# A change to a kernel

A Trainium2 kernel in raw Bass. Each change is traced through the code before it is run; then its result is given, and at the end why.

## The inputs

From the reference program:

~~~python
D_MODEL = 1024
BATCH = 1
SEQ = 512
DEPTH = 1
DEC_BATCH = 8
DEC_SEQ = 4
PAST_LEN = 1024
PAGE_SIZE = 128
HEAD_DIM = 64
N_HEADS = (D_MODEL // 2) // HEAD_DIM
H_KV = 2
GROUP = N_HEADS // H_KV
CMP_BLOCK = 32
CMP_STRIDE = 16
CMP_HIDDEN = 2 * HEAD_DIM
SEL_BLOCK = 64
TOP_N = 16
WINDOW = 512
D_CONV = D_MODEL // 2
CONV_WIDTH = 3
D_FF = 128 * ((8 * D_MODEL // 3 + 127) // 128)
N_BUCKETS = 32
MAX_DISTANCE = 128
Q_BLOCK = 64
N_SUB = 3
EPS = 1e-6
NEG_INF = -1e9
FORCE_BONUS = 1e3
IN_SIZES = (N_HEADS * HEAD_DIM, 2 * H_KV * HEAD_DIM, 2 * H_KV * HEAD_DIM, 2 * H_KV * HEAD_DIM,
            3 * N_HEADS, D_CONV, D_CONV, D_CONV, 2 * D_MODEL)
IN_WIDTH = sum(IN_SIZES)
kernel_name = "nsa_shortconv_macaron_adaln_step"
_drawn_inputs = setup_inputs
def setup_inputs(seed: int = 0) -> dict:
    key = jax.random.key(seed)
    ks = iter(jax.random.split(key, 32))
    nrm = lambda shape, scale: jax.random.normal(next(ks), shape, jnp.float32) * scale
    n_pages = PAST_LEN // PAGE_SIZE
    n_used = DEC_BATCH * n_pages
    n_phys = n_used + max(1, n_used // 4)
    win_buf = min(WINDOW, PAST_LEN)
    kv_row = (2, H_KV, HEAD_DIM)
    inputs = {
        "x_prompt": nrm((BATCH, SEQ, D_MODEL), 1.0),
        "x_sample": nrm((DEC_BATCH, DEC_SEQ, D_MODEL), 1.0),
        "cache_kv_cmp": nrm((DEPTH, n_phys, PAGE_SIZE) + kv_row, 1.0),
        "cache_kv_sel": nrm((DEPTH, n_phys, PAGE_SIZE) + kv_row, 1.0),
        "state_kv_win": nrm((DEPTH, DEC_BATCH, win_buf) + kv_row, 1.0),
        "state_conv": nrm((DEPTH, DEC_BATCH, CONV_WIDTH - 1, D_CONV), 1.0),
        "page_table": jax.random.permutation(next(ks), n_phys)[:n_used].reshape(DEC_BATCH, n_pages).astype(jnp.int32),
        "c_prompt": nrm((BATCH, D_MODEL), 1.0),
        "c_sample": nrm((DEC_BATCH, D_MODEL), 1.0),
        "w_ada": nrm((DEPTH, D_MODEL, N_SUB * 3 * D_MODEL), 0.5 * D_MODEL ** -0.5),
        "b_ada": nrm((DEPTH, N_SUB * 3 * D_MODEL), 0.02),
        "g_norm": 1.0 + nrm((DEPTH, N_SUB, D_MODEL), 0.05),
        "w_ffn1_gu": nrm((DEPTH, D_MODEL, 2 * D_FF), D_MODEL ** -0.5),
        "w_ffn1_down": nrm((DEPTH, D_FF, D_MODEL), D_FF ** -0.5),
        "w_ffn2_gu": nrm((DEPTH, D_MODEL, 2 * D_FF), D_MODEL ** -0.5),
        "w_ffn2_down": nrm((DEPTH, D_FF, D_MODEL), D_FF ** -0.5),
        "w_in": nrm((DEPTH, D_MODEL, IN_WIDTH), D_MODEL ** -0.5),
        "w_cmp1": nrm((DEPTH, 2, CMP_BLOCK, HEAD_DIM, CMP_HIDDEN), (CMP_BLOCK * HEAD_DIM) ** -0.5),
        "w_cmp2": nrm((DEPTH, 2, CMP_HIDDEN, HEAD_DIM), CMP_HIDDEN ** -0.5),
        "pe_cmp": nrm((DEPTH, 2, CMP_BLOCK, HEAD_DIM), 0.1),
        "w_conv": nrm((DEPTH, CONV_WIDTH, D_CONV), CONV_WIDTH ** -0.5),
        "w_nsa_out": nrm((DEPTH, N_HEADS * HEAD_DIM, D_MODEL), (N_HEADS * HEAD_DIM) ** -0.5),
        "w_conv_out": nrm((DEPTH, D_CONV, D_MODEL), D_CONV ** -0.5),
        "w_out": nrm((DEPTH, D_MODEL, D_MODEL), D_MODEL ** -0.5),
        "rel_bias": nrm((N_BUCKETS, N_HEADS), 0.5),
        "g_final": 1.0 + nrm((D_MODEL,), 0.05),
    }
    return inputs
def setup_inputs(seed=0):
    import zlib
    import numpy as np
    out = dict(_drawn_inputs(seed))
    spreads = {}
    factors = {'cache_kv_cmp': 7.028, 'cache_kv_sel': 8.0, 'pe_cmp': 8.0, 'rel_bias': 5.191}
    for name, (base, spread) in spreads.items():
        noise = np.random.default_rng([zlib.crc32(name.encode()), seed]).standard_normal(out[name].shape)
        drawn = base * np.exp(spread * noise) if base else spread * noise
        out[name] = __import__('jax').numpy.asarray(drawn.astype(out[name].dtype))
    for name, factor in factors.items():
        out[name] = (out[name] * factor).astype(out[name].dtype)
    return out
~~~

## The kernel

This version passes the check below. Parts that the changes do not touch are left out, as marked.

~~~python
from contextlib import ExitStack
import numpy as np
import concourse.bass as bass
from concourse import mybir
F32 = mybir.dt.float32
F32R = mybir.dt.float32r
I32 = mybir.dt.int32
ALU = mybir.AluOpType
ACT = mybir.ActivationFunctionType
AX = mybir.AxisListType
P = 128
D = 1024
# ... lines 13 to 21 left out
PAST, PAGE = 1024, 128
NPG = PAST // PAGE
# ... lines 24 to 46 left out
STEPS = NPAIR - PLAIN
# ... lines 48 to 94 left out
def build(nc, d):
    with ExitStack() as ctx:
        def sb(stack, name, shape, dt=F32):
            return stack.enter_context(nc.sbuf_tensor(name, shape, dt))
        def sem(name):
            return ctx.enter_context(nc.semaphore(name))
# ... lines 101 to 148 left out
        ptab = sb(ctx, "ptab", [1, NB * NPG], I32)
# ... lines 150 to 155 left out
        ch_1 = sb(s0, "ch_1", [P, 2 * NPG, 8, 2, 2, 8])
# ... lines 157 to 159 left out
        next_2 = sb(s0, "next_2", [P, 2 * NPG, 8, 2, 2, 4])
# ... lines 161 to 166 left out
        ch_0 = sb(s0, "ch_0", [P, 2 * NPG, 8, 2, 2, 8])
# ... lines 168 to 175 left out
        next_3 = sb(s1, "next_3", [P, 2 * NPG, 8, 2, 2, 4])
        sb(s1, "in_use_c", [P, 5568])
        next_1 = sb(s1, "next_1", [P, 2 * NPG, 8, 2, 2, 4])
# ... lines 179 to 233 left out
        kv = sb(sc0, "kv", [P, 4, NPG + 4, P])
# ... lines 235 to 284 left out
        def cache_rows(t):
            return ch_0 if t % 2 else ch_1
        def next_rows(t):
            return (next_2, next_1, next_2, next_3)[t]
# ... lines 289 to 332 left out
            if j == A22:
                e.wait_ge(whole, ug + 2 * (PLAIN + i) + 2)
            else:
                done = ORDER[:ORDER.index((i, j)) + 1]
                e.wait_ge(part, 6 * STEPS * n + sum(x != A22 for _, x in done))
        def wait_used(e, ug, n, i, j):
            if j == S4:
                e.wait_ge(unit_used, ug + 2 * (PLAIN + i) + 2)
            else:
                done = ORDER[:ORDER.index((i, j)) + 1]
                e.wait_ge(st_used, 6 * STEPS * n + sum(x != S4 for _, x in done))
        def mB(m):
            return mB_last[:, :] if m == KD - 1 else mB_first[:, m, :]
        def f(ap):
            return ap.bitcast(F32)
        STEPS_AT = (((0, 1, 4), (2, 3), (5, 6, 7)), ((0, 1), (2, 3, 4), (5, 6, 7)))
        LAST_PAGES_AT = (2, 3, 5, 6)
        consts_in = sem("consts_in")
        vec_in = sem("vec_in")
        comp_in = sem("comp_in")
        comp1_in = sem("comp1_in")
        w2_in = sem("w2_in")
# ... lines 355 to 360 stand in the diff
        toep_out = sem("toep_out")
        x_in = [sem(f"x_in{half}") for half in range(2)]
        x_sq = sem("x_sq")
        x_sum = sem("x_sum")
        cond_in = sem("cond_in")
        ada_in = [sem(f"ada_in{i}") for i in range(ADAS)]
        ada_tile_in = [sem(f"ada_tile_in{k}") for k in range(KD)]
        ada_used = sem("ada_used")
        f_ready = sem("f_ready")
        f_copied = sem("f_copied")
        flip_ready = sem("flip_ready")
        flip_copied = sem("flip_copied")
        csil_zero = sem("csil_zero")
        csil_ready = sem("csil_ready")
        part_copied = sem("part_copied")
        ada_turned = sem("ada_turned")
        ada_copied = sem("ada_copied")
        mods_ready = sem("mods_ready")
        cond4_in = sem("cond4_in")
        csil4_zero = sem("csil4_zero")
        csil4_ready = sem("csil4_ready")
        pad_zero = sem("pad_zero")
# ... lines 383 to 386 left out
        pre_ready = sem("pre_ready")
        hid_ready = sem("hid_ready")
        w1_summed = sem("w1_summed")
        next_made = sem("next_made")
        folded = sem("folded")
# ... lines 392 to 505 left out
        JOBS = [(i, br, rp) for i in (0, 3, 2, 1) for br in range(3) for rp in range(2)]
# ... lines 507 to 537 left out
            n = nkeys(*JOBS[j][:2])
            c = 256 * (s // 2) if short(j) else 0
            return PS[:, score_slot(j, s) % 3, c:c + n]
        def toep_cols(i, br):
            c = 384 - P * i
            return slice(c + 31, c + 32 + 16 * (8 * i + 6), 16) if br == 0 else slice(c, 512)
        @block.sync
        def _(sp_):
            e = sp_
            page_regs = [e.alloc_register(f"page{j}") for j in range(NPG)]
            e.dma_start(ptab[:, :], d["ptab"]).then_inc(ptab_in, 16)
            e.dma_start(w1_0[:, :, :], d["w1"][:, 0]).then_inc(comp_in, 16)
            def ada_rows(g, k):
                if g < ADA_LAST:
                    return d["w_ada"][4 * g:4 * g + 4, :, k, :].rearrange("l p n -> p l n")
                return d["w_ada_t"][:, :, P * k:P * k + P].rearrange("n p m -> p n m")
            def first_raw(u):
                e.dma_start(raw[:, u, :, :].rearrange("p k m -> p (k m)"), d["w_gu1"][u]).then_inc(raw_in[u], 16)
            e.wait_ge(ptab_in, 16)
            def pages(t, starts=(0, NPG)):
                for j0 in starts:
                    e.load(page_regs, ptab[0:1, 16 * t + j0:16 * t + j0 + NPG])
                    for j in range(NPG):
# ... lines 561 to 567 stand in the diff
                    e.wait_ge(flip_ready, NH)
                if x >= ADAS:
                    e.wait_ge(ada_used, KD + x - ADAS + 1)
                e.dma_start(ada[:, x % ADAS, :].rearrange("p (l n) -> p l n", l=4), ada_rows(g, k)
                            ).then_inc(ada_in[x % ADAS], 16)
            pages(0, (0,))
            e.dma_start(w1_1[:, :, :], d["w1"][:, 1]).then_inc(comp1_in, 16)
            pages(1)
            e.wait_ge(f_copied, 4)
# ... lines 577 to 586 stand in the diff
            for hd in range(NH):
                e.dma_start(hank[:, hd, :], bass.AP(tensor=d["F"].tensor, offset=hd * (LA + LW) + 516,
                                                    ap=[[1, P], [1, 512]])).then_inc(hank_in, 16)
            def load(u, src, more=0):
                s = u % RAWS
                n = src.shape[-1] // P
                if u >= RAWS:
                    e.wait_ge(lo_ready, u - RAWS + 1 + more)
                e.dma_start(raw[:, s, 0:n, :].rearrange("p k m -> p (k m)"), src).then_inc(raw_in[s], 16)
            def row(ap, i):
                return ap[bass.ds(i, 1)].rearrange("o p n -> (o p) n")
            def ffn_loads(w_gu, w_dn, ug, ud):
                for u in range(4):
                    load(ug + u, w_gu[u])
                with e.Fori(0, KF // 2 - 1) as i:
                    for j in range(4):
                        load(ug + 4 + j, row(w_gu, 4 * i + 4 + j), 4 * i)
                for j, (k0, n) in enumerate(DOWN_K):
                    load(ud + j, w_dn[0][:, k0 * P:(k0 + n) * P])
                with e.Fori(1, KD) as m:
                    for j, (k0, n) in enumerate(DOWN_K):
                        load(ud + j, row(w_dn, m)[:, k0 * P:(k0 + n) * P], 4 * m)
# ... lines 609 to 637 left out
            def cached_window(hb, v):
                for b in range(4):
                    e.dma_start(kv[:, b, NPG:NPG + 4, :], d["win_tiles"][v, 4 * hb + b]).then_inc(kv_in[0], 16)
            def cached_pages(hb, v, part, rows=range(4)):
                for b in rows:
                    j0 = (4 * hb + b) * NPG + 4 * part
                    e.load(page_regs[0:4], ptab[0:1, j0:j0 + 4])
# ... lines 645 to 739 left out
        def _(e):
# ... lines 741 to 747 left out
            def add_taps(p):
                e.wait_ge(taps_copied, p)
                e.tensor_tensor(taps[:, 0:2, :], taps[:, 0:2, :], taps[:, 2:3, :].broadcast_to([P, 2, P]), ALU.add
                                ).then_inc(taps_added, 1)
# ... lines 752 to 773 left out
                    s3 = smod[:, k % 4, :].rearrange("p (b q) -> p b q", b=NB)
                    gain = mods[:, 24 * n + 8 + k, 1:NMOD].unsqueeze(2).broadcast_to([P, NB, SQ])
                    shift = mods[:, 24 * n + k, 1:NMOD].unsqueeze(2).broadcast_to([P, NB, SQ])
                    e.wait_ge(nt_ready, c + 1)
                    e.tensor_tensor(s3, t3, gain, ALU.mult).then_inc(ns_part, 1)
                    e.wait_ge(ns_part, c + 1)
                    e.tensor_tensor(t3, s3, shift, ALU.add).then_inc(ns_mod, 1)
            for n in range(4):
                if n == 2:
                    for m in range(KD):
                        e.wait_ge(gate_free, m + 1)
                        e.wait_ge(psum_free, O_CO + m + 1)
                        e.tensor_tensor(sgB[:, m % 2, :], sgB[:, m % 2, :], mB(m), ALU.mult).then_inc(gated, 1)
                        e.wait_ge(gated, m + 1)
                        e.tensor_tensor(mB(m), mB(m), sgB[:, m % 2, :], ALU.add).then_inc(mb_ready, 1)
                    e.wait_ge(mb_ready, KD)
                    e.wait_ge(p_pv, TR0[-1])
                    e.memset(csil4[:, :, :], 0.0).then_inc(csil4_zero, 1)
                    for m in range(KD - 2):
                        e.wait_ge(psum_free, O_NSA + m + 1)
                        e.tensor_tensor(work(m), work(m), mB(m), ALU.add).then_inc(m_ready, 1)
                if n > 0:
# ... lines 796 to 804 stand in the diff
                    modulate_samples(n)
                if n == 0:
                    for p in range(6, 8):
                        add_taps(p)
                if n == 1:
                    e.wait_ge(psum_free, O_WIN + 22)
                    e.tensor_copy(conv_st[:, 0:CONV_S].rearrange("p (c b q) -> p c b q", c=KC, b=NB),
                                  fulls[:, :, :, 2:2 + SQ]).then_inc(conv_packed, 1)
                    e.tensor_copy(conv_st[:, CONV_S:CONV_END].rearrange("p (c j) -> p c j", c=KC),
                                  fullp[:, :, TP:TP + 2]).then_inc(conv_packed, 1)
        @block.scalar
        def _(e):
            e.dma_start(cs[:, :, :], d["cT"]).then_inc(cond_in, 16)
            e.dma_start(oneh[:, :], d["oneh"]).then_inc(bias_in, 16)
            e.dma_start(relx[:, :], d["relx"]).then_inc(bias_in, 16)
            def ada0_load(k):
                if k >= ADA_RING:
                    e.wait_ge(ada_used, k - ADA_RING + 1)
                e.dma_start(ada0[:, k % ADA_RING, :, :], d["w_ada"][0:4, :, k, :].rearrange("l p n -> p l n")
                            ).then_inc(ada_tile_in[k], 16)
            page_regs_a = [e.alloc_register(f"page_a{j}") for j in range(NPG)]
            e.wait_ge(ptab_in, 16)
            e.load(page_regs_a, ptab[0:1, NPG:2 * NPG])
            for j in range(NPG):
                r = e.snap(page_regs_a[j], min_val=0, max_val=NPHYS - 1)
                e.dma_start(cache_rows(0)[:, NPG + j].rearrange("p a b c n -> p (a b c n)"),
# ... lines 831 to 837 left out
            def cache_hidden(p):
                t, c = divmod(p, 2)
                if p == 0:
                    e.wait_ge(pe_copied, 1)
                elif t:
                    e.wait_ge(cmp_ready, t)
                e.wait_ge(pre_ready, p + 1)
                if p == 0:
                    pre = PS[:, 4, 1:257].rearrange("p (g b n) -> p g b n", g=2, b=2)
                    for g in range(2):
                        ins = e.activation(hid[:, c, g, :, 0:NC], pre[:, g, :, 0:NC],
                                           ACT.Gelu_apprx_tanh, bias=peb[:, c:c + 1])
                    ins.then_inc(hid_ready, 1)
                    return
                e.wait_ge(hid_ready, p)
                e.activation(taps[:, :, :].rearrange("p s n -> p (s n)"), PS[:, 4 + p % 2, 0:3 * P], ACT.Copy
                             ).then_inc(taps_copied, 1)
                e.wait_ge(taps_added, p)
                for odd in range(2):
                    n = 32 - odd
                    ins = e.activation(hid[:, c, :, :, odd:odd + 2 * n - 1:2].rearrange("p g b n -> p (g b) n"),
                                       taps[:, odd, :].rearrange("p (x n) -> p x n", x=4)[:, :, 0:n],
                                       ACT.Gelu_apprx_tanh, bias=peb[:, c:c + 1])
                ins.then_inc(hid_ready, 1)
# ... lines 862 to 937 left out
            def gate_units(ug, ud, og, n):
# ... lines 939 to 959 left out
                for i in range(1, STEPS):
                    f = PLAIN + i
                    last = i == STEPS - 1
# ... lines 963 to 974 left out
                    if not last:
                        hi(ug, n, i + 1, A11)
                    hi(ug, n, i, A22)
                    if last:
                        hidden_hi(16, og)
                    copied(n, i, S3, U3)
                    hi(ug, n, i, S4)
                wait_used(e, ug, n, STEPS - 1, A12)
                e.wait_ge(raw_in[ud % RAWS], 16 * (ud // RAWS + 1))
                e.activation(wh[:, ud % SPLITS, 0:unit_k(ud), :], raw[:, ud % RAWS, 0:unit_k(ud), :], ACT.Copy
                             ).then_inc(hi_ready, 1)
                first_silu(n, STEPS - 1)
                for fi in (17, 18, 19):
                    hidden_hi(fi, og)
                second_silu(n, STEPS - 1)
                split(ud + 1)
                hidden_hi(20, og)
                hidden_hi(21, og)
            def down(ud):
                with e.Fori(0, KD - 1) as m:
                    for j in range(4):
                        split(ud + j + 2, 4 * m)
                for u in range(ud + 4 * KD - 2, ud + 4 * KD + 2):
                    if u < U_END:
                        split(u)
            def down1():
# ... lines 1001 to 1021 stand in the diff
            cache_hidden(5)
            split(0)
            split(1)
            norm(0)
            cache_hidden(6)
            cache_hidden(7)
            split_first(U_GU1 + 2)
            gate_units(U_GU1, U_DN1, O_GU1, 0)
            down1()
            norm(1, uh2)
            def s_turned(hb, k):
                if (k, hb) == (6, 1):
                    e.wait_ge(v_used, 1)
                for q in (2 * (k - 6), 2 * (k - 6) + 1):
                    e.wait_ge(s_work, S_ITEMS * hb + 5 + q + 1)
                    bank = PS[:, turned_bank(q), :].rearrange("p (a r) -> p a r", a=4)
                    if q < 3:
                        e.activation(pT[:, 4 * q:4 * q + 4, :], bank, ACT.Copy).then_inc(s_free, 1)
                    else:
                        e.activation(pT[0:TS, 12:14, :], bank[0:TS, 0:2, :], ACT.Copy)
                        e.activation(pT[0:NC, 14, :], bank[0:NC, 2, :], ACT.Copy).then_inc(s_free, 1)
            def s_exps(hb, j):
# ... lines 1044 to 1089 left out
            def last_pages(b):
                if b == 0:
                    e.wait_ge(s_work, S_ITEMS + 4)
                j0 = (4 + b) * NPG + 4
                e.load(page_regs_a[0:4], ptab[0:1, j0:j0 + 4])
# ... lines 1095 to 1190 left out
        def _(e):
# ... lines 1192 to 1212 left out
                    PS[:, turn_bank(g), 0:n * P].rearrange("p (t q c) -> p q t c", t=n, q=4)[:, :, :, 0:NMOD],
                    vec[:, V_BADA + a:V_BADA + b].rearrange("p (q t) -> p q t", q=4).unsqueeze(3).broadcast_to(
                        [P, 4, n, NMOD]), ALU.add).then_inc(ada_copied, 1)
            def gain(n):
                at_n = mods[:, 24 * n + 8:24 * n + 16, :]
                return e.scalar_tensor_tensor(
                    out=at_n, in0=at_n, scalar=1.0,
                    in1=vec[:, V_G + 8 * n:V_G + 8 * n + 8].unsqueeze(2).broadcast_to([P, KD, NMOD]),
                    op0=ALU.add, op1=ALU.mult)
            def half_gate(n):
                at_n = mods[:, 24 * n + 16:24 * n + 24, :]
                return e.tensor_scalar(at_n, at_n, 0.5, None, ALU.mult)
            def turn_bias(hd):
                e.wait_ge(flip_ready, hd + 1)
                e.tensor_copy(toep[:, hd, :], PS[:, FLIP_BANK[hd % 2], :]).then_inc(flip_copied, 1)
            def cache_keys(t):
                e.wait_ge(cmp_ready, t + 1)
                e.tensor_copy(kcT[:, 2 * t:2 * t + 2, :], PS[:, CMP_BANK, 0:2 * NC].rearrange("p (b n) -> p b n", b=2))
                e.tensor_copy(vc[:, 2 * t:2 * t + 2, :], PS[0:NC, CMP_BANK, P:3 * P].rearrange("p (b f) -> p b f", b=2)
                              ).then_inc(cmp_copied, 1)
            def position_bias():
                e.wait_ge(pe_part, 1)
# ... lines 1235 to 1265 stand in the diff
                e.wait_ge(hi_ready, u + 1 + more)
                e.tensor_tensor(wl[:, u % SPLITS, 0:n, :], raw[:, u % RAWS, 0:n, :], f(wh[:, u % SPLITS, 0:n, :]),
                                ALU.subtract).then_inc(lo_ready, 1)
            def lo_first(u):
                p, n = PAIRS.index(u - 2), unit_k(u) // 2
                e.wait_ge(hi_half, p + 1)
                e.tensor_tensor(wl[:, u % SPLITS, 0:n, :], raw[:, u % RAWS, 0:n, :], f(wh[:, u % SPLITS, 0:n, :]),
                                ALU.subtract).then_inc(lo_half, 1)
            def lo_second(u):
                n = unit_k(u) // 2
                e.wait_ge(hi_ready, u + 1)
                e.tensor_tensor(wl[:, u % SPLITS, n:2 * n, :], raw[:, u % RAWS, n:2 * n, :],
                                f(wh[:, u % SPLITS, n:2 * n, :]), ALU.subtract).then_inc(lo_ready, 1)
            def inv_root(n):
                e.wait_ge(ssum_ready, n + 1)
                e.tensor_scalar(root5[:, 0:5], PS[:, sum_bank(n), 0:5], 1.0 / D, EPS, ALU.mult, ALU.add
                                ).then_inc(ms_ready, 1)
                e.wait_ge(root_ready, n + 1)
                e.reciprocal(root5[:, 0:5], root5[:, 0:5]).then_inc(rinv_ready, 1)
                e.wait_ge(rinv_ready, n + 1)
                e.tensor_tensor(rinv[:, 0:3 * P].rearrange("p (t q) -> p t q", t=3),
                                ident.unsqueeze(1).broadcast_to([P, 3, P]),
                                root5[:, 0:3].unsqueeze(2).broadcast_to([P, 3, P]), ALU.mult).then_inc(diag_ready, 1)
                e.tensor_scalar(rinv[:, 3 * P:TP], ident, root5[:, 3:4], None, ALU.mult)
                e.tensor_scalar(rinv[:, TP:T], ident[:, P - TS:P], root5[:, 4:5], None, ALU.mult
                                ).then_inc(diag_ready, 1)
                if n:
                    e.wait_ge(spread_ready, 2 * n + 1)
            def norm(n, hi=None, low=None):
                def scaled(k):
                    if k == 0:
                        e.tensor_tensor(normed(n, k)[:, 0:HT], h[:, k, 0:HT], rinv_psum(n)[:, 0, :], ALU.mult)
                        e.wait_ge(spread_ready, 2 * n + 2)
                        e.tensor_tensor(normed(n, k)[:, HT:T], h[:, k, HT:T], rinv_psum(n)[:, 1, :], ALU.mult
                                        ).then_inc(nt_ready, 1)
# ... lines 1301 to 1316 stand in the diff
                    keep_part(0)
                    add_bias(0)
                    e.wait_ge(ada_copied, 1)
                    gain(0).then_inc(mods_ready, 1)
                for k in range(KD):
                    if n and k + 3 < KD:
                        if n == 1 and k:
                            e.wait_ge(u_lo, 8 * n + k)
                        scaled(k + 3)
                    e.wait_ge(u_hi, 8 * n + k + 1)
                    if n == 1:
                        e.tensor_tensor(low[:, k, :], work(k), f(hi[:, k, :]), ALU.subtract).then_inc(u_lo, 1)
                    else:
                        e.tensor_tensor(x_rounded(k, 1), halves(normed(n, k)), f(x_rounded(k, 0)), ALU.subtract
                                        ).then_inc(u_lo, 1)
                if n == 0:
                    cache_keys(2)
                lo_first((U_GU1, U_WIN, U_GU2)[n] + 2)
                e.wait_ge(u_lo, 8 * n + KD)
            def residual(m, more, gate, slot, of, n):
                at = slice(m, m + 1) if isinstance(more, int) else bass.ds(more + m, 1)
                gat = slice(gate + m, gate + m + 1) if isinstance(more, int) else bass.ds(more + m + gate, 1)
# ... lines 1339 to 1353 left out
            def st_low(ug, n, i, j):
                q = ORDER.index((i, j))
                wait_split(e, st_hi, hi_ready, ug, n, i, j)
                ins = e.tensor_tensor(half_slot(wl, ug, q), operand(ug, i, j), f(half_slot(wh, ug, q)), ALU.subtract)
# ... lines 1358 to 1361 left out
            def weight_sum(ug, n, i, j):
# ... lines 1363 to 1365 left out
                in0, in1, op = {S1: (v[:, 0:4], v[:, 4:8], ALU.add), S2: (S[:, 0], g[:, 0:4], ALU.subtract),
                                S3: (g[:, 0:4], v[:, 0:4], ALU.subtract), S4: (g[:, 4:8], S[:, 1], ALU.subtract)}[j]
# ... lines 1368 to 1374 left out
            def token_sum(n, nn, name):
# ... lines 1376 to 1385 left out
                e.tensor_tensor(Xf[:, SETS[name], 1], in0, in1, ALU.subtract).then_inc(t_made, 1)
            def token_lo(n, name):
# ... lines 1388 to 1390 left out
                e.tensor_tensor(X[:, SETS[name], 1], Xf[:, SETS[name], 1], f(X[:, SETS[name], 0]), ALU.subtract
                                ).then_inc(t_lo, 1)
            def hidden_lo(fi, n):
                e.wait_ge(hid_hi, KF * n + fi + 1)
                e.tensor_tensor(hl[:, fi, :], hx[:, fi, :], f(hidden(fi)), ALU.subtract).then_inc(hid_lo, 1)
            def first_layer(u):
# ... lines 1397 to 1399 left out
                g, x = divmod(u - ADA_UNIT + 1, KD)
                if x == 0 and 1 <= g < ADA_GROUPS:
                    keep_part(g)
                g, x = divmod(u - TURN_UNIT, KD)
                if x == 0 and 0 <= g < ADA_GROUPS - 1:
                    add_bias(g + 1)
            def gate_units(ug, ud, og, n, nn):
# ... lines 1407 to 1472 left out
                for i in range(1, STEPS):
                    f = PLAIN + i
                    last = i == STEPS - 1
# ... lines 1476 to 1489 left out
                    if not last:
# ... lines 1491 to 1501 left out
                    if not last:
                        weight_sum(ug, n, i + 1, S1)
                    st_low(ug, n, i, A22)
                    if last:
                        hidden_lo(15, n)
                    c22(i)
                    if not last:
# ... lines 1509 to 1520 left out
                    hidden_lo(fi, n)
                if n == 0:
                    e.wait_ge(mods_ready, 2)
            def down1():
                for u in range(4 * KD):
                    if u < 4 * KD - 1:
                        lo(U_DN1 + u + 2)
                    if u % 4 == 3:
                        e.wait_ge(unit_used, U_DN1 + u + 1)
                        residual(u // 4, 0, 16, u // 4 % 2, O_DN1, 0)
                lo(U_DN1 + 4 * KD + 1)
            def down(ud, od, gate, n):
                with e.Fori(0, KD // 2 - 1) as i:
                    for m in range(2):
                        for j in range(4):
                            lo(ud + 4 * m + j + 2, 8 * i)
                        e.wait_ge(unit_used, ud + 4 * m + 4 + 8 * i)
                        residual(m, 2 * i, gate, m, od, n)
                for m in range(KD - 2, KD):
                    for j in range(3 if m == KD - 1 else 4):
                        if ud + 4 * m + j + 2 < U_END:
                            lo(ud + 4 * m + j + 2)
                    e.wait_ge(unit_used, ud + 4 * m + 4)
# ... lines 1544 to 1552 stand in the diff
                e.wait_ge(x_sq, k - 3)
                e.wait_ge(x_sum, k - 5)
                e.tensor_tensor(rinv[:, :], rinv[:, :], normed(0, k), ALU.add).then_inc(x_sum if k == 6 else sq_last, 1)
            e.wait_ge(vec_in, 16)
            e.wait_ge(consts_in, 16)
            norm(0)
            gate_units(U_GU1, U_DN1, O_GU1, 0, 0)
            down1()
            norm(1, uh2, ul2)
            keep_part(ADA_MID)
            e.memset(fullp[:, :, 0:2], 0.0).then_inc(conv_set, 1)
            def sample_queries():
                chain(e.memset(qb[:, :, :, :, :], 0.0))
                for g in range(2):
                    for q in range(SQ):
                        ins = e.tensor_copy(
                            qb[64 * g:64 * g + 64, :, :, 4 * g:4 * g + 4, SQ - 1 - q].rearrange("p a b r -> p (a b) r"),
                            qT[64 * g:64 * g + 64, :, TP:T].rearrange("p r (b q) -> p q b r", q=SQ)[:, q])
                ins.then_inc(qb_ready, 1)
            def s_item(hb, w):
                e.wait_ge(s_work, S_ITEMS * hb + w + 1)
            def s_read(hb, w, ins):
                ins.then_inc(s_free, 1)
# ... lines 1576 to 1641 left out
            def s_output(hb):
                e.wait_ge(so_hi, hb + 1)
                for g in range(2):
                    for q in range(SQ):
                        ins = e.tensor_tensor(sample_o(ol, g, hb, q), sample_psum(g, hb, q),
                                              f(sample_o(oh, g, hb, q)), ALU.subtract)
# ... lines 1648 to 1667 left out
            for n in range(23):
# ... lines 1669 to 1677 left out
                else:
                    ct, what = divmod(n - 11, 3)
# ... lines 1680 to 1726 left out
                if n >= 11:
                    ct, what = divmod(n - 11, 3)
# ... lines 1729 to 1731 left out
                    elif what == 2:
                        e.wait_ge(y_hi, ct + 1)
                        e.tensor_tensor(yl[:, ct, :], tmp[:, 1, :], f(yh[:, ct, :]), ALU.subtract).then_inc(y_lo, 1)
# ... lines 1735 to 1777 left out
            def p_output(j):
                i = JOBS[j][0]
                e.wait_ge(po_hi, outputs(j))
                e.tensor_tensor(ol[:, :, P * i:P * i + P], prompt_psum(), f(oh[:, :, P * i:P * i + P]), ALU.subtract
# ... lines 1782 to 1798 left out
            def merged_lo(m):
                e.wait_ge(m_hi, m + 1)
                e.tensor_tensor(ml[:, m, :], work(m), f(mh[:, m, :]), ALU.subtract).then_inc(m_lo, 1)
# ... lines 1802 to 1841 left out
        def _(e):
# ... lines 1843 to 1845 left out
                a, b = 512 * c, min(512 * c + 512, LA + LW)
                if c >= 2:
                    e.wait_ge(f_copied, c - 1)
                mm(PS[0:NH, 2 + c % 2, 0:b - a], relx[:, :], oneh[:, a:b], start=True, stop=True).then_inc(f_ready, 1)
            def position_bias():
                e.wait_ge(comp1_in, 16)
                e.wait_ge(pad_zero, 1)
                e.wait_ge(vec_in, 16)
                for c in range(2):
                    for kt in range(16):
                        q = kt % 4
                        ins = mm(PS[32 * q:32 * q + 32, PE_BANK, P * c:P * c + P],
                                 vec[:, V_PE + 16 * c + kt:V_PE + 16 * c + kt + 32], (w1_0, w1_1)[c][:, kt, :],
                                 start=kt < 4, stop=kt >= 12, skip_group_check=True)
                ins.then_inc(pe_part, 1)
            def position_total():
                e.wait_ge(pe_kept, 1)
                for c in range(2):
                    ins = mm(PS[:, PE_BANK, 2 * P + c:2 * P + c + 1], part0[:, P * c:P * c + P], cst[:, C_SUM:C_SUM + 1],
                             start=True, stop=True)
                ins.then_inc(pe_ready, 1)
            def compress(p, products=range(24)):
# ... lines 1868 to 1874 stand in the diff
                for x in products:
                    kind, lp = divmod(x, 8)
                    rows = cache_rows(t)[:, :, lp, c, :, :]
                    w, moving, slot = ((w1_sum[:, c, lp, :], rows[:, :, :, 1:8:2], 2),
                                       (w1[:, lp, :], rows[:, :, :, 0:8:2], 0),
                                       (w1[:, 8 + lp, :], next_rows(t)[:, :, lp, c, :, :], 1))[kind]
                    ins = mm(PS[:, 4 + p % 2, P * slot:P * slot + P].rearrange("p (g j n) -> p g j n", g=2, n=4),
                             w, moving.rearrange("p j g n -> p g j n"),
                             start=(x == 0), stop=(x == 23), skip_group_check=True)
                if products[-1] == 23:
                    ins.then_inc(pre_ready, 1)
            def compress_first():
                e.wait_ge(comp_in, 16)
                for b in range(2):
                    js = slice(NPG * b, NPG * b + NPG)
                    if b == 0:
                        e.wait_ge(ch_in[0], 16 * NPG)
                    else:
                        e.wait_ge(ch_second_in, 16 * NPG)
                    for x in range(16):
                        m, lp = divmod(x, 8)
                        ins = mm(PS[:, 4, 1 - m:257 - m].rearrange("p (g j n) -> p g j n", g=2, n=8)[:, :, js],
                                 w1_0[:, 8 * m + lp, :],
                                 cache_rows(0)[:, js, lp, 0, :, :].rearrange("p j g n -> p g j n"),
                                 start=(x == 0), stop=(x == 15), skip_group_check=True)
                ins.then_inc(pre_ready, 1)
            def compressed(t):
                e.wait_ge(w2_in, 16)
                e.wait_ge(hid_ready, 2 * t + 2)
                if t:
                    e.wait_ge(cmp_copied, t)
                else:
                    e.wait_ge(pe_copied, 1)
                for g in range(2):
                    mm(PS[64 * g:64 * g + 64, CMP_BANK, 0:2 * NC].rearrange("p (b n) -> p b n", b=2), w2[:, 0, :],
                       hid[:, 0, g, :, 0:NC], start=True, stop=True)
                for b in range(2):
                    for g in range(2):
                        c0 = P + b * P + 64 * g
                        ins = mm(PS[0:NC, CMP_BANK, c0:c0 + HD], hid[:, 1, g, b, 0:NC], w2[:, 1, :], start=True, stop=True)
                ins.then_inc(cmp_ready, 1)
            def ada_step(x):
                g, k = divmod(x, KD)
# ... lines 1918 to 1960 left out
            def unit(u, slot, xh, xl, k0, first, last, more=0, ready=None):
# ... lines 1962 to 1968 left out
                for k in range(n):
# ... lines 1970 to 1973 left out
                    for w, x in ((wh, xh), (wh, xl), (wl, xh)):
                        for a in range(2):
                            ins = mm(o[:, a, :], w[:, u % SPLITS, k, :], x(k0 + k, a),
                                     start=(first and k == 0 and w is wh and x is xh),
                                     stop=(last and k == n - 1 and w is wl))
# ... lines 1979 to 2050 left out
            def first_layer(u):
# ... lines 2052 to 2058 left out
                g, x = divmod(u - TURN_UNIT, KD)
                if x == 0 and 0 <= g < ADA_GROUPS - 1:
                    ada_turn(g + 1)
            def gate_units(ug, og, n, nn):
# ... lines 2063 to 2072 left out
                if n == 0:
                    compressed(3)
# ... lines 2075 to 2113 left out
                        first_layer(2 * f + 1)
                late_passes(STEPS - 1)
            def down1():
                for m in range(KD):
                    e.wait_ge(psum_free, O_DN1 + m - 1 if m else O_DN1 - 2)
                    for j, (k0, nk) in enumerate(DOWN_K):
                        u = 4 * m + j
                        unit(U_DN1 + u, m % 2, hidden_half, tiles(hl), k0, j == 0, j == 3, 0, (hid_lo, 0) if m == 0 else None)
            def down(ud, od, n):
                def tile(m, i=0, ready=None):
                    e.wait_ge(psum_free, od + m - 1 + 2 * i if m else od - 2)
                    for j, (k0, nk) in enumerate(DOWN_K):
                        unit(ud + 4 * m + j, m % 2, hidden_half, tiles(hl), k0, j == 0, j == 3, 8 * i, ready)
                tile(0, 0, (hid_lo, KF * n))
                tile(1)
                with e.Fori(0, KD // 2 - 1) as i:
                    tile(2, i)
                    tile(3, i)
            compress_first()
            position_bias()
            compress(1, range(0, 6))
            e.wait_ge(csil_ready, 1)
# ... lines 2136 to 2152 stand in the diff
            ada_step(5)
            compress(6, range(0, 12))
            ada_step(6)
            ada_step(7)
            compress(6, range(12, 18))
            ada_turn(0)
            compress(6, range(18, 24))
            compressed(2)
            compress(7)
            gate_units(U_GU1, O_GU1, 0, 0)
            down1()
            norm_sum(1)
            norm_spread(1)
            for k in STEPS_AT[0][2]:
                ada_step(ADA_MID * KD + k)
            def s_step(hb, k):
                q_all = qb[:, hb].rearrange("p b h q -> p (b h q)")
                bank = PS[:, S_BANK, :]
                base = S_ITEMS * hb
                if k == 0:
                    if hb:
                        e.wait_ge(so_lo, 1)
# ... lines 2175 to 2179 left out
                    for b in range(4):
                        rows = slice(32 * b, 32 * b + 32)
                        ins = mm(PS[rows, S_BANK, 2 * TS:2 * TS + NC], q_all[:, rows], kcT[:, 4 * hb + b, :],
                                 start=True, stop=True)
                    ins.then_inc(s_work, 1)
                elif k <= 3:
                    x0 = {1: NPG, 2: 0, 3: 4}[k]
                    e.wait_ge(s_free, base if (hb, k) == (1, 3) else base + k)
                    e.wait_ge(kv_in[k - 1], KV_IN[k - 1] * (2 * hb + 1))
                    for b in range(4):
                        rows = slice(32 * b, 32 * b + 32)
                        ins = mm(PS[rows, PREP_BANK if (hb, k) == (1, 3) else S_BANK, :], q_all[:, rows],
# ... lines 2192 to 2208 left out
                elif k == 8:
# ... lines 2210 to 2215 left out
                    for x in range(13):
                        for b in range(4):
                            rows = slice(32 * b, 32 * b + 32)
                            p_x, v_x = (pT[:, x, rows], kv[:, b, x, :]) if x < 12 else \
                                (pT[0:NC, 14, rows], vc[:, 4 * hb + b, :])
                            ins = mm(PS[rows, S_BANK, 0:P], p_x, v_x, start=False, stop=(x == 12),
# ... lines 2222 to 2290 left out
            def fill(n):
                for _ in range(n):
                    x, k = divmod(chunk[0], KD)
# ... lines 2294 to 2307 left out
            def p_score(j, s):
# ... lines 2309 to 2311 left out
                rows = slice(64 * g, 64 * g + 64)
                keys = kcp[rows, 0:n] if br == 0 else kT[rows, br, 0:n]
# ... lines 2314 to 2316 left out
                mm(score_psum(j, s), qT[rows, r, P * i:P * i + P], keys, start=True, stop=True).then_inc(p_scores, 1)
# ... lines 2318 to 2355 left out
            for j in range(len(JOBS)):
# ... lines 2357 to 2360 left out
                for part_, n in enumerate(fills(j)):
# ... lines 2362 to 2364 left out
                    last = j == len(JOBS) - 1
                    fill(n // 2 if last else n)
# ... lines 2367 to 2370 left out
                    if last:
# ... lines 2372 to 2495 left out
~~~

## The check

Each version is built for the chip and then run in the instruction-level simulator with its race detector on. The run must end, and the outputs must be finite and agree with the reference within bounds. A version can fail by a data race, a semaphore race, a deadlock, NaN or inf, wrong values, a read of memory that it has not written, or a refusal by the build. The simulator fills memory that was never written with NaN and refuses most reads of bytes that still belong to an earlier tile. The race detector takes semaphore waits and drains, with what follows from them, as order. Queue order serves between TensorE's matmuls and transposes, except in the row-tile case below; on another engine it does not order a compute instruction's write after an earlier compute instruction's read, whatever the distance. It also counts as data races, when nothing orders them, two engines on one PSUM bank and 32-partition quadrant, reads included; two matmuls from different row tiles of one tiling mode into one bank and quadrant; and two Pool instructions in which different Q7 cores both read or both write the same 16 partitions, the cores being counted from each operand's start partition. A wait on an engine's compute instruction covers its earlier compute instructions. Most reads of SBUF or PSUM bytes last written under another tensor's name are refused, padding included.

## Change 1, to the kernel above

~~~diff
--- before.py
+++ after.py
@@ -355,6 +355,7 @@
         ptab_in = sem("ptab_in")
         ch_in = [sem(f"ch_in{i}") for i in range(2)]
         ch_second_in = sem("ch_second_in")
+        ch_third_in = sem("ch_third_in")
         bias_in = sem("bias_in")
         bias_out = sem("bias_out")
         hank_in = sem("hank_in")
@@ -561,7 +562,7 @@
                         r = e.snap(page_regs[j], min_val=0, max_val=NPHYS - 1)
                         e.dma_start(cache_rows(t)[:, j0 + j].rearrange("p a b c n -> p (a b c n)"),
                                     d["cmp_pages"][bass.ds(r, 1)].rearrange("o p n -> (o p) n")
-                                    ).then_inc(ch_in[t % 2], 16)
+                                    ).then_inc(ch_third_in if (t, j0) == (1, 0) else ch_in[t % 2], 16)
             def ada_load(x):
                 g, k = divmod(KD + x, KD)
                 if x == 0:
@@ -577,10 +578,10 @@
             e.dma_start(d["F"], Fsb[:, :]).then_inc(bias_out, 16)
             e.wait_ge(pre_ready, 2)
             pages(2)
+            e.wait_ge(pre_ready, 4)
+            pages(3)
             first_raw(0)
             first_raw(1)
-            e.wait_ge(pre_ready, 4)
-            pages(3)
             first_raw(2)
             first_raw(3)
             e.wait_ge(bias_out, 16)
@@ -796,9 +797,10 @@
                     e.wait_ge(ssum_ready, n)
                 else:
                     weight_sums()
+                    add_taps(1)
                 sum_squares(n)
                 if n == 0:
-                    for p in range(1, 6):
+                    for p in range(2, 6):
                         add_taps(p)
                 if n < 3:
                     e.wait_ge(mods_ready, n + 1)
@@ -1001,21 +1003,22 @@
                 for u in range(4 * KD):
                     split(U_DN1 + u + 2)
             e.wait_ge(ch_second_in, 16 * NPG)
+            e.wait_ge(ch_third_in, 16 * NPG)
             for half in range(2):
                 ks = slice(4 * half, 4 * half + 4)
                 e.dma_start(h[:, ks, :], d["xT"][:, ks, :]).then_inc(x_in[half], 16)
             for k in range(4):
                 ada0_load(k)
             cache_hidden(0)
+            cache_hidden(1)
             e.wait_ge(x_in[1], 16)
             for k in range(4, KD):
                 e.activation(normed(0, k), h[:, k, :], ACT.Square).then_inc(x_sq, 1)
-            cache_hidden(1)
             ada0_load(4)
             cache_hidden(2)
+            cache_hidden(3)
             ada0_load(5)
             root(0)
-            cache_hidden(3)
             ada0_load(6)
             ada0_load(7)
             cache_hidden(4)
@@ -1235,31 +1238,28 @@
                 e.tensor_copy(part0[:, 0:2 * P], PS[:, PE_BANK, 0:2 * P]).then_inc(pe_kept, 1)
                 e.wait_ge(pe_ready, 1)
                 e.tensor_copy(peb[:, :], PS[:, PE_BANK, 2 * P:2 * P + 2]).then_inc(pe_copied, 1)
-            def fold(t):
+            def fold(p):
+                t, c = divmod(p, 2)
                 if t == 0:
                     e.wait_ge(ch_in[0], 16 * NPG)
                     e.wait_ge(ch_second_in, 16 * NPG)
                 elif t == 2:
                     e.wait_ge(ch_in[0], 16 * 3 * NPG)
+                elif t == 1:
+                    e.wait_ge(ch_third_in, 16 * NPG)
+                    e.wait_ge(ch_in[1], 16 * NPG)
                 else:
-                    e.wait_ge(ch_in[1], 16 * (t + 1) * NPG)
+                    e.wait_ge(ch_in[1], 16 * 3 * NPG)
                 if t == 3:
                     e.wait_ge(bias_out, 16)
-                rows, after = cache_rows(t), next_rows(t)
-                if t == 0:
-                    x = rows[:, :, :, 1].rearrange("p j l g (n a) -> p (j l) g n a", a=2)
-                    y = after[:, :, :, 1].rearrange("p j l g n -> p (j l) g n")
-                    page = 8
-                else:
-                    x = rows[:, :, :, :, :, :].rearrange("p j l c g (n a) -> p (j l c) g n a", a=2)
-                    y = after[:, :, :, :, :, :].rearrange("p j l c g n -> p (j l c) g n")
-                    page = 16
-                last = 15 * page
+                x = cache_rows(t)[:, :, :, c].rearrange("p j l g (n a) -> p (j l) g n a", a=2)
+                y = next_rows(t)[:, :, :, c].rearrange("p j l g n -> p (j l) g n")
+                last = 15 * 8
                 e.tensor_tensor(y[:, :, :, 0:3], x[:, :, :, 1:4, 0], x[:, :, :, 0:3, 1], ALU.subtract)
-                e.tensor_tensor(y[:, 0:last, :, 3], x[:, page:16 * page, :, 0, 0], x[:, 0:last, :, 3, 1], ALU.subtract)
-                e.tensor_tensor(y[:, last:16 * page, :, 3], x[:, last:16 * page, :, 3, 0],
-                                x[:, last:16 * page, :, 3, 1], ALU.subtract).then_inc(next_made, 1)
-                e.wait_ge(next_made, t + 1)
+                e.tensor_tensor(y[:, 0:last, :, 3], x[:, 8:16 * 8, :, 0, 0], x[:, 0:last, :, 3, 1], ALU.subtract)
+                e.tensor_tensor(y[:, last:16 * 8, :, 3], x[:, last:16 * 8, :, 3, 0],
+                                x[:, last:16 * 8, :, 3, 1], ALU.subtract).then_inc(next_made, 1)
+                e.wait_ge(next_made, p)
                 e.tensor_tensor(x[:, :, :, :, 0], x[:, :, :, :, 0], x[:, :, :, :, 1], ALU.subtract).then_inc(folded, 1)
             def lo(u, more=0, nk=None):
                 n = nk or unit_k(u)
@@ -1301,16 +1301,19 @@
                     else:
                         e.tensor_tensor(halves(normed(n, k)), halves(h[:, k, :]), rinv_psum(n), ALU.mult
                                         ).then_inc(nt_ready, 1)
+                if n == 0:
+                    fold(4)
                 inv_root(n)
                 if n == 0:
-                    fold(2)
+                    fold(5)
                     e.wait_ge(pre_ready, 4)
                     e.wait_ge(spread_ready, 1)
                 for k in range(KD if n == 0 else 3):
                     scaled(k)
                 if n == 0:
                     cache_keys(0)
-                    fold(3)
+                    fold(6)
+                    fold(7)
                     cache_keys(1)
                     lo(0)
                     lo(1)
@@ -1544,9 +1547,10 @@
                     residual(m, 0, gate, m % 2, od, n)
                 if ud + 4 * KD + 1 < U_END:
                     lo(ud + 4 * KD + 1)
-            fold(0)
+            fold(1)
             position_bias()
-            fold(1)
+            fold(2)
+            fold(3)
             e.wait_ge(x_sq, 2)
             e.tensor_tensor(rinv[:, :], normed(0, 4), normed(0, 5), ALU.add).then_inc(x_sum, 1)
             for k in (6, 7):
@@ -1868,7 +1872,7 @@
                 t, c = divmod(p, 2)
                 if products[0] == 0:
                     e.wait_ge(w1_summed, c + 1)
-                    e.wait_ge(folded, t + 1)
+                    e.wait_ge(folded, p)
                     if p >= 2:
                         e.wait_ge(hid_ready, p - 1)
                 w1 = (w1_0, w1_1)[c]
@@ -2136,17 +2140,17 @@
             e.wait_ge(consts_in, 16)
             position_total()
             compress(1, range(6, 24))
+            compress(2)
+            compressed(0)
             ada_step(0)
-            compress(2)
+            compress(3)
             ada_step(1)
-            compressed(0)
             norm_sum(0)
-            compress(3, range(0, 12))
+            compress(4, range(0, 12))
             norm_spread(0)
-            compress(3, range(12, 24))
+            compress(4, range(12, 24))
             ada_step(2)
             ada_step(3)
-            compress(4)
             compressed(1)
             ada_step(4)
             compress(5)
~~~

### Trace

1. The diff, in order. A semaphore `ch_third_in` is added. `pages` sends the first eight DMAs of t=1 to it. SP issues `pages(3)` before `first_raw(0)` and `first_raw(1)`. Pool moves `add_taps(1)` ahead of `sum_squares(0)`. ACT waits on `ch_third_in` before loading `h`, and runs `cache_hidden(1)` before the squares and `cache_hidden(3)` before `root(0)`. `fold` works per product p (one c half of `cache_rows(t)` and `next_rows(t)`), and its waits and counts change. `norm(0)` has `fold(4)` before `inv_root`, `fold(5)` after it, then `fold(6)` and `fold(7)`. The startup folds are 1, 2, 3. `compress` waits `folded >= p`. PE reorders its compress, compressed, ada and norm calls.

2. Counts on the page semaphores. `ch_in[0]`: `pages(0,(0,))` gives 8*16 = 128 and `pages(2)` gives 256, so 384 in all. `fold(4)` and `fold(5)` wait 16*3*8 = 384, which agrees. `ch_third_in` reaches 128 from t=1, j0=0. `ch_in[1]`: j0=8 of t=1 gives 128, `pages(3)` gives 256, total 384. `fold(2)` and `fold(3)` wait 128 on each; `fold(6)` and `fold(7)` wait 384. The old 512 counted all 32 pages on one semaphore.

3. Could increments of `pages(3)` satisfy the 128 wait early? They are issued after `e.wait_ge(pre_ready, 4)`. That needs `compress(3)`, which waits `folded >= 3`, and `fold(3)` had already passed its 128 wait. The increments are ordered, so there is no semaphore race.

4. `next_made` and `folded`. Calls come as p = 1, 2, 3, 4, 5, 6, 7, one increment each. At p=1 the value is 1 and the wait is 1; at p=4 both are 4; at p=7 both are 7. `folded` likewise equals p after `fold(p)`. `compress(1)` waits 1, `compress(4)` waits 4, `compress(7)` waits 7. `compress_first` reads c=0 of t=0 unfolded, so no `fold(0)` is owed.

5. Shapes. `cache_rows(t)[:, :, :, c]` is [P,16,8,2,8]. The j stride is 256 elements and the l stride is 32, so (j l) merges to 128. `x[:, 8:128]` against `x[:, 0:120]` is the next page at the same l, 120 rows each. The tail is `120:128`. This is the old t=0 form with c in place of 1. With a indexed, each operand has three free dimensions, and both SBUF inputs start at the same partition, so the VectorE quadrant warning is not met.

6. Inside a fold the last instruction overwrites `x[..., 0]`, which the first three read. `e.wait_ge(next_made, p)` stands between; the increment is on the third instruction and covers the earlier two. The in-place output uses the same elements as its first input.

7. Does `fold(3)` disturb `compress(2)`? `fold(3)` touches c=1 of `ch_0` and `next_1`; `compress(2)` reads c=0 of both. The bytes are disjoint. `compress(3)` waits for 3.

8. Reuse of `ch_1` and `next_2`. `fold(5)` overwrites `next_2` c=1, which `compress(1)` read. `pages(2)` follows `pre_ready >= 2`, and `fold(5)` waits for all of `pages(2)`, so the read is finished. `fold(4)` writes c=0 of `next_2`, which no t=0 product reads. `pages(3)` overwrites `ch_0` after `pre_ready >= 4`, with `compress(2)` and `compress(3)` done. `next_3` still has `bias_out` in front, through `if t == 3`.

9. PE trip by hand. `compress_first` gives pre 1 and `compress(1)` gives pre 2. `compress(2)` needs folded 2 and hid 1, giving pre 3. `compressed(0)` needs hid 2, that is `cache_hidden(1)`. ACT runs `cache_hidden(1)` right after `cache_hidden(0)`; it needs pre 2 and `taps_added >= 1`.

10. Who gives `taps_added` 1? Pool's `add_taps(1)` follows `weight_sums()`, which gives the `w1_summed` that `compress(1)` needs. It waits only `taps_copied >= 1`, from ACT. ACT issues the `h` loads before `cache_hidden(0)`, so `sum_squares(0)` finds its data later. No circle here.

11. ACT next: the squares, then `ada0_load(4)`, which can ask at most for an ada step. `ada_step(0)` follows `compressed(0)`, whose hid 2 is already made. `cache_hidden(2)` needs pre 3, `cmp_ready` 1 and taps 2; Pool reaches `add_taps(2)` after `sum_squares(0)`. `cache_hidden(3)` needs pre 4. `compress(3)` needs folded 3 and hid 2, both available before `norm_sum(0)`. The old place of `compress(3)`, after `norm_sum(0)`, would have risked a circle with `root(0)`; the new order puts it earlier.

12. The middle knot. DVE's `fold(4)` needs `pages(2)`, hence pre 2, and nothing from `root(0)`. `inv_root(0)` needs `norm_sum(0)`, which follows `compress(3)` and `ada_step(1)`. PE then enters `compress(4)` part one: folded 4 precedes `inv_root` on DVE, and hid 3 precedes `root(0)` on ACT. `norm_spread(0)` waits for the diagonals; `root(0)` is free to run once ACT has passed `cache_hidden(3)` and `ada0_load(5)`, whose latest plausible need is `ada_step(1)`, already before `norm_sum(0)`. This closes.

13. After it: DVE `fold(5)`, pre 4, scaling, `cache_keys(0)` giving `cmp_copied` 1. `compressed(1)` takes that and hid 4, and `cache_hidden(4)` takes `cmp_ready` 2. `compress(5)` needs folded 5 and hid 4. `fold(6)` and `fold(7)` need `pages(3)`, gated by pre 4 only. `cache_keys(1)` follows `compressed(1)`. `compress(6)` and `compress(7)` need hid 5 and 6, from `cache_hidden(4)` and `cache_hidden(5)`. `lo(0)` needs `split(0)` after `cache_hidden(5)`; its raw tile loads after pre 4.

14. PSUM banks. `compress(4)` writes bank 4, last read by `cache_hidden(2)`; hid 3 orders that. `compress(3)` writes bank 5 after hid 2. The new neighbour is `compress(4)` running while DVE reads `sum_bank(0)` in `inv_root`. The value of `sum_bank(0)` is left out. In the old order `cache_hidden(2)` could read bank 4 around `norm_sum(0)`, which makes bank 4 an unlikely choice, though this is not proof. The `rinv_psum` banks already lived beside `compress(4)`.

15. Buffers written through `hid` and `taps`: `cache_hidden(2)` writes `hid` after `cmp_ready >= 1`, and `taps` after hid 2, with Pool's add already consumed. The squares into `normed(0, 4..7)` only move later, and DVE reads them behind `x_sq`. The scaling still stands behind `pre_ready >= 4`, which frees `next_1`. Aliases of `normed` are left out.

16. Weighing. Counts, halves, buffer reuse and the cross-engine order all close on printed lines. The riskiest new access is `fold(5)` overwriting `next_2`, closed by `e.wait_ge(ch_in[0], 16 * 3 * NPG)` behind `e.wait_ge(pre_ready, 2)`. What remains is the unprinted `sum_bank(0)` and the hidden waits in the ada and norm helpers. The forecast is that the version passes.

Verdict before the run: it passes the check (chance of passing: 86 in 100).

### Result

The version passed the check.

## Why change 1 passed

A near version failed with a semaphore race:

~~~text
SemaphoreRace: Activation (I-2272) waits for semaphore $107 ch_in1 >= 128, which can be met by SP (I-120) (incremented it to 16), SP (I-127) (incremented it to 32), SP (I-134) (incremented it to 48), SP (I-141) (incremented it to 64), SP (I-148) (incremented it to 80), SP (I-155) (incremented it to 96), SP (I-162) (incremented it to 112), SP (I-169) (incremented it to 128) and also by SP (I-177) (incremented it to 144), SP (I-184) (incremented it to 160), SP (I-191) (incremented it to 176), SP (I-198) (incremented it to 192), SP (I-205) (incremented it to 208), SP (I-212) (incremented it to 224), SP (I-219) (incremented it to 240), SP (I-226) (incremented it to 256): on hardware the wait may [cut]
~~~

From that version to this one:

~~~diff
--- before.py
+++ after.py
@@ -356,4 +356,5 @@
         ch_in = [sem(f"ch_in{i}") for i in range(2)]
         ch_second_in = sem("ch_second_in")
+        ch_third_in = sem("ch_third_in")
         bias_in = sem("bias_in")
         bias_out = sem("bias_out")
@@ -562,5 +563,5 @@
                         e.dma_start(cache_rows(t)[:, j0 + j].rearrange("p a b c n -> p (a b c n)"),
                                     d["cmp_pages"][bass.ds(r, 1)].rearrange("o p n -> (o p) n")
-                                    ).then_inc(ch_in[t % 2], 16)
+                                    ).then_inc(ch_third_in if (t, j0) == (1, 0) else ch_in[t % 2], 16)
             def ada_load(x):
                 g, k = divmod(KD + x, KD)
@@ -1003,5 +1004,5 @@
                     split(U_DN1 + u + 2)
             e.wait_ge(ch_second_in, 16 * NPG)
-            e.wait_ge(ch_in[1], 16 * NPG)
+            e.wait_ge(ch_third_in, 16 * NPG)
             for half in range(2):
                 ks = slice(4 * half, 4 * half + 4)
@@ -1245,6 +1246,9 @@
                 elif t == 2:
                     e.wait_ge(ch_in[0], 16 * 3 * NPG)
+                elif t == 1:
+                    e.wait_ge(ch_third_in, 16 * NPG)
+                    e.wait_ge(ch_in[1], 16 * NPG)
                 else:
-                    e.wait_ge(ch_in[1], 16 * (t + 1) * NPG)
+                    e.wait_ge(ch_in[1], 16 * 3 * NPG)
                 if t == 3:
                     e.wait_ge(bias_out, 16)
~~~

The easiest place to break was page loading for t=1. SP starts sixteen DMAs for it with no semaphore wait between the two groups of eight, only the load of the page registers. In the near version all of them raised `ch_in[1]`, while ACT waited for `16 * NPG` = 128, half of the 256. The message lists both groups: increments to 128 by I-120 through I-169, then to 256 by I-177 through I-226. Any mixture could meet the wait.

`.then_inc(ch_third_in if (t, j0) == (1, 0) else ch_in[t % 2], 16)` gives the first group its own semaphore, and ACT waits on that one for its full total, 8*16 = 128. The deciding rule is in the message and in the Trainium skill's DMA page: DMAs in flight that share a semaphore can fill each other's count, and completion is not in issue order.

`fold(2)` and `fold(3)` must see both groups, so they wait 128 on each semaphore. The 128 on `ch_in[1]` cannot be met by `pages(3)`, which stands behind `e.wait_ge(pre_ready, 4)`, hence behind `compress(3)` and `fold(3)`. For t=3 the total on `ch_in[1]` is 128 + 256 = 384, which is `16 * 3 * NPG`.

On a chip. No chip run of this version is shown, and a pass in the simulator leaves that open.

The trace in hindsight. Steps 2 and 3 decided it: they recount 128 and 384 correctly and keep `pages(3)` out of the folds' wait. They never test ACT's own wait, nor ask why the two t=1 groups need separate semaphores, so the main risk is closed only in part. Step 5 is false in "each operand has three free dimensions": `y[:, 0:last, :, 3]` and its inputs have two, as do the tail's operands. Step 16 names `fold(5)` as riskiest; the near run points to the page semaphore instead. Step 12 leans on a "latest plausible need" and step 14 on an unprinted `sum_bank(0)`; step 15 leaves aliases of `normed` open. The pass settles these for the simulator only.

To carry over. When a new wait asks for part of a batch of DMAs in flight, check that its semaphore is raised by that part alone up to the awaited value, then recount every other wait on the semaphores that were split.
